# A change to a kernel

A Trainium2 kernel in Tile. Each change is traced through the code before it is run; then its result is given, and at the end why.

## The inputs

From the reference program:

~~~python
D_MODEL = 1024
BATCH = 1
SEQ = 512
DEPTH = 2
N_MIXERS = 2
N_POOL_LAYERS = (DEPTH + 1) // 2
N_ATTN_LAYERS = DEPTH // 2
POOL_WINDOWS = (2, 4, 8, 16)
N_POOL_GROUPS = len(POOL_WINDOWS)
POOL_GC = D_MODEL // N_POOL_GROUPS
HEAD_DIM = 64
N_HEADS = D_MODEL // HEAD_DIM
N_KV_HEADS = 4
N_GROUPS = N_HEADS // N_KV_HEADS
WINDOW = 128
BLOCK = 128
QKV_DIM = (N_HEADS + 2 * N_KV_HEADS) * HEAD_DIM
D_FF = 2816
CONV_W = 3
RMS_EPS = 1e-6
kernel_name = "hybrid_pool_swa_sink_alibi_convffn"
_drawn_inputs = setup_inputs
def setup_inputs(seed: int = 0) -> dict:
    key = jax.random.key(seed)
    ks = jax.random.split(key, 16)
    f32 = jnp.float32
    nrm = lambda k, shape, s: jax.random.normal(k, shape, f32) * s
    return {
        "x": nrm(ks[0], (BATCH, SEQ, D_MODEL), 1.0),
        "pool_w": nrm(ks[1], (N_POOL_LAYERS, N_POOL_GROUPS, POOL_GC, POOL_GC), POOL_GC ** -0.5),
        "pool_b": nrm(ks[2], (N_POOL_LAYERS, N_POOL_GROUPS, POOL_GC), 0.02),
        "pool_scale": 1.0 + nrm(ks[3], (N_POOL_LAYERS, D_MODEL), 0.05),
        "attn_w_qkv": nrm(ks[4], (N_ATTN_LAYERS, D_MODEL, QKV_DIM), D_MODEL ** -0.5),
        "attn_b_qkv": nrm(ks[5], (N_ATTN_LAYERS, QKV_DIM), 0.02),
        "attn_sinks": nrm(ks[6], (N_ATTN_LAYERS, N_HEADS), 0.5),
        "attn_w_o": nrm(ks[7], (N_ATTN_LAYERS, N_HEADS * HEAD_DIM, D_MODEL), (N_HEADS * HEAD_DIM) ** -0.5),
        "norm_mix": 1.0 + nrm(ks[8], (DEPTH, D_MODEL), 0.05),
        "norm_ffn": 1.0 + nrm(ks[9], (DEPTH, D_MODEL), 0.05),
        "ffn_w_in": nrm(ks[10], (DEPTH, D_MODEL, 2 * D_FF), D_MODEL ** -0.5),
        "ffn_conv_w": nrm(ks[11], (DEPTH, CONV_W, 2 * D_FF), CONV_W ** -0.5),
        "ffn_conv_b": nrm(ks[12], (DEPTH, 2 * D_FF), 0.02),
        "ffn_w_out": nrm(ks[13], (DEPTH, D_FF, D_MODEL), D_FF ** -0.5),
        "norm_f": 1.0 + nrm(ks[14], (D_MODEL,), 0.05),
    }
def setup_inputs(seed=0):
    import zlib
    import numpy as np
    out = dict(_drawn_inputs(seed))
    spreads = {}
    factors = {'pool_b': 2.841, 'attn_b_qkv': 4.116, 'attn_sinks': 3.635, 'ffn_conv_b': 3.384}
    for name, (base, spread) in spreads.items():
        noise = np.random.default_rng([zlib.crc32(name.encode()), seed]).standard_normal(out[name].shape)
        drawn = base * np.exp(spread * noise) if base else spread * noise
        out[name] = jnp.asarray(drawn.astype(out[name].dtype))
    for name, factor in factors.items():
        out[name] = (out[name] * factor).astype(out[name].dtype)
    return out
~~~

## The kernel

This version passes the check below. Parts that the changes do not touch are left out, as marked.

~~~python
from contextlib import ExitStack
import concourse.bass as bass
import concourse.tile as tile
from concourse import mybir
from concourse._compat import with_exitstack
from concourse.masks import make_identity
F32 = mybir.dt.float32
F32R = mybir.dt.float32r
I32 = mybir.dt.int32
AF = mybir.ActivationFunctionType
ALU = mybir.AluOpType
AX = mybir.AxisListType
P = 128
D = 1024
S = 512
HS = S // 2
NC = D // P
NT = S // P
SQ = 32
NB = S // SQ
WINDOWS = (2, 4, 8, 16)
BW = P + 16
FF = 2816
NF = FF // P
GROUPS = ((4, True), (4, True), (3, False))
DOWN0 = (3, 3, 4, 4, 4, 4)
PLAIN = 7
SETS = ((2, 2), (2, 2))
HD = 64
NH = 16
NKV = 4
EPS = 1e-6
MASKED = -1.0e32
V_PB = 0
V_PS = V_PB + NC
V_NM = V_PS + NC
V_NFF = V_NM + 2 * NC
V_BQKV = V_NFF + 2 * NC
V_CW = V_BQKV + 12
V_CB = V_CW + 2 * 3 * 2 * NF
V_BV = V_CB + 2 * 2 * NF
V_SINK = V_BV + 256
NV = V_SINK + NH
@with_exitstack
def trunk(ctx: ExitStack, tc: tile.TileContext, x_tok, x_t, vecs, w_pool, w_kq, w_v, w_o, gain, w_in, w_half, w_down, w_end, w_tok, out):
    nc = tc.nc
    V, A, G, T = nc.vector, nc.scalar, nc.gpsimd, nc.tensor
    PSUM = bass.MemoryType.PSUM
    cst = ctx.enter_context(tc.tile_pool(name="cst", bufs=1))
    wp = ctx.enter_context(tc.tile_pool(name="wp", bufs=4))
    xp = ctx.enter_context(tc.tile_pool(name="xp", bufs=NC))
    sm = ctx.enter_context(tc.tile_pool(name="sm", bufs=2))
    def small(pool, n, words, dt=F32, **kw):
        return pool.tile([P, words], dt, **kw)[:, :n]
    pp = ctx.enter_context(tc.tile_pool(name="pp", bufs=1, space=PSUM))
    banks = [pp.tile([P, S], F32, name=f"bank{i}") for i in range(8)]
    rings = {}
    def bank(tag):
        rings[tag].append(rings[tag].pop(0))
        return banks[rings[tag][-1]]
    def mm3(ps, w, x, start, stop, **kw):
        (wh, wl), (xh, xl) = w, x
        T.matmul(ps, lhsT=wh, rhs=xh, start=start, stop=False, **kw)
        T.matmul(ps, lhsT=wh, rhs=xl, start=False, stop=False, **kw)
        T.matmul(ps, lhsT=wl, rhs=xh, start=False, stop=stop, **kw)
    def fetch(src, n, name):
        raw = wp.tile([P, 1024], F32, tag="raw", name=f"{name}_raw", bufs=3)
        nc.sync.dma_start(raw[:, :n], src)
        return raw
    def weights(src, n, name, eng=None, raw=None, step=1024, pin=lambda ins: ins):
        raw = raw or fetch(src, n, name)
        h = wp.tile([P, 1024], F32R, tag="wh", name=f"{name}_h")
        l = wp.tile([P, 1024], F32R, tag="wl", name=f"{name}_l")
        pin(A.activation(h[:, :n], raw[:, :n], AF.Copy))
        for a in range(0, n, step):
            o = slice(a, min(a + step, n))
            (eng or V).tensor_tensor(l[:, o], raw[:, o], h[:, o].bitcast(F32), ALU.subtract)
        return h, l
    def part(w, k, m=P):
        return tuple(t[:, k * m : (k + 1) * m] for t in w)
    def in_weights(layer, j, s, eng=None, raw=None, pin=lambda ins: ins):
        return weights(w_in[layer][j, s], D, f"wi{layer}_{j}_{s}", eng, raw, 256 if eng else 1024, pin)
    pin = tc.keep_in_program_order
    eps = small(cst, 1, 32, name="eps")
    V.memset(eps, EPS)
    def load_root(x, name):
        A.activation(small(sm, 1, 32, tag="root", name=name), x, AF.Sqrt)
    load_root(eps, "root0")
    first = tc.tile_pool(name="first", bufs=1)
    fst = first.__enter__()
    xt = fst.tile([P, NT, D], F32, name="xt")
    for i in range(NT):
        nc.sync.dma_start(xt[:, i, :], x_tok[i * P : (i + 1) * P, :])
    vec = small(cst, NV, -(-NV // 64) * 64, name="vec")
    wpool_raw = [fst.tile([P, 1024], F32, name=f"wpool{g}_raw") for g in range(2)]
    for g in range(2):
        nc.sync.dma_start(wpool_raw[g], w_pool[:, g * 1024 : (g + 1) * 1024])
    nc.sync.dma_start(vec, vecs)
    hp = [xp.tile([P, 2 * S], F32, tag="h", name=f"h{c}", bufs=NC // 2) for c in range(NC // 2)]
    h = [hp[c // 2][:, (c % 2) * S : (c % 2 + 1) * S] for c in range(NC)]
    def col(i):
        return vec[:, i : i + 1]
    ident = cst.tile([P, P], F32, name="ident")
    make_identity(nc, ident)
    rc = small(fst, 16, 64, name="rc")
    for t in range(15):
        V.memset(rc[:, t : t + 1], 1.0 / (t + 1))
    band = fst.tile([P, 8, BW], F32, name="band")
    def edge_copy(g):
        a = WINDOWS[g] - 1
        pin(V.tensor_copy(band[:, 4 + g, a:], band[:, g, a:]))
    for g, w in enumerate(WINDOWS):
        b = band[:, g, :]
        V.memset(b, 1.0 / w)
# ... lines 115 to 120 left out
    groups = cst.tile([P, P], F32, name="groups")
    squares = [ident[:, g * SQ : (g + 1) * SQ] for g in range(P // SQ)]
    G.tensor_tensor(groups[:, :SQ], squares[0], squares[1], ALU.add)
    for q in squares[2:]:
        G.tensor_tensor(groups[:, :SQ], groups[:, :SQ], q, ALU.add)
    for g in range(1, P // SQ):
        G.tensor_copy(groups[:, g * SQ : (g + 1) * SQ], groups[:, :SQ])
    def rsqrt_mean(dst, ssq, n, root=False):
        def tmp(k, dt=F32):
            return small(sm, n, 16, dt, tag=f"rs_{k}", name=f"rs_{k}", bufs=4)
        v = tmp("v")
        y = tmp("y")
        if root:
            pin(A.activation(y, ssq, AF.Sqrt, bias=eps, scale=1.0 / D))
            pin(V.tensor_scalar(v, ssq, -0.5 / D, -0.5 * EPS, ALU.mult, ALU.add))
            pin(V.reciprocal(y, y))
        else:
            V.tensor_scalar(v, ssq, 1.0 / D, EPS, ALU.mult, ALU.add)
            sh = tmp("i", I32)
            V.tensor_scalar(sh, v.bitcast(I32), 1, None, ALU.logical_shift_right)
            V.tensor_scalar(y.bitcast(I32), sh, -1.0, float(0x5F3759DF), ALU.mult, ALU.add)
            V.tensor_scalar(v, v, -0.5, None, ALU.mult)
        t = tmp("t")
        steps = 1 if root else 3
        for it in range(steps):
            z = dst if it == steps - 1 else y
            if n == 1:
                V.scalar_tensor_tensor(t, y, y, v, ALU.mult, ALU.mult)
            else:
                V.tensor_tensor(t, y, y, ALU.mult)
                V.tensor_tensor(t, t, v, ALU.mult)
            V.scalar_tensor_tensor(z, t, 1.5, y, ALU.add, ALU.mult)
    class Norm:
        def __init__(self, name):
            self.name = name
            self.acc = None
        def square(self, c, lo, hi, sq=None):
            sq = sq or sm.tile([P, S], F32, tag="sq", name=f"{self.name}_sq{c}_{lo}")
            A.activation(sq[:, lo:hi], h[c][:, lo:hi], AF.Square)
            return sq
        def add(self, c, lo=0, hi=S, eng=G):
            if self.acc is None:
                self.acc = sm.tile([P, S], F32, tag="sqa", name=f"{self.name}_acc", bufs=1)
                A.activation(self.acc[:, lo:hi], h[c][:, lo:hi], AF.Square)
                return
            sq = self.square(c, lo, hi)
            eng.tensor_tensor(self.acc[:, lo:hi], self.acc[:, lo:hi], sq[:, lo:hi], ALU.add)
        def stats(self, ps, root=False):
            part = small(sm, NB, 32, tag="r", name=f"{self.name}_part")
            V.tensor_reduce(part, self.acc.rearrange("p (b i) -> p b i", i=SQ), AX.X, ALU.add, apply_transpose=True)
            T.matmul(ps[:, :NB], lhsT=groups, rhs=part, start=True, stop=True)
            r = small(sm, NB, 32, tag="r", name=f"{self.name}_r")
            rsqrt_mean(r, ps[:, :NB], NB, root)
            return r
        def spread(self, r):
            wide = sm.tile([P, S], F32, tag="sq", name=f"{self.name}_wide")
            A.activation(wide.rearrange("p (b i) -> p b i", i=SQ), r.unsqueeze(2).to_broadcast([P, NB, SQ]), AF.Copy)
            rb = sm.tile([P, S], F32, tag="rb", name=f"{self.name}_rb", bufs=1)
            V.transpose(rb, wide)
            return rb
    def split_scaled(src, g, name, pin=lambda ins: ins):
        xh = xp.tile([P, S], F32R, tag="xh", name=f"{name}_h")
        xl = xp.tile([P, S], F32R, tag="xl", name=f"{name}_l")
        pin(A.activation(xh, src, AF.Copy, scale=g))
        pin(V.scalar_tensor_tensor(xl, src, g, xh.bitcast(F32), ALU.mult, ALU.subtract))
        return xh, xl
    def pool_mixer(norm, xs, ws):
        r0 = small(fst, NT, 32, name="r0")
        ss0 = small(fst, 2 * NT, 32, name="ss0")
        warm = small(fst, BW, 192, name="warm")
        V.memset(warm, 0.0)
        for i in range(12):
            T.matmul(banks[-1][:, :BW], lhsT=warm[:, :P], rhs=warm, start=True, stop=True)
        for i in range(NT):
            cut = D // 2 if i == 0 else D
            junk = fst.tile([P, D], F32, tag="junk", name=f"junk{i}")
            if cut < D:
                for g in range(2):
                    edge_copy(g)
                pin(
                    V.tensor_tensor_reduce(
                        out=junk[:, cut:],
                        in0=xt[:, i, cut:],
                        in1=xt[:, i, cut:],
                        scale=1.0,
                        scalar=0.0,
                        op0=ALU.mult,
                        op1=ALU.add,
                        accum_out=ss0[:, NT : NT + 1],
                    )
                )
            pin(A.activation(junk[:, :cut], xt[:, i, :cut], AF.Square, accum_out=ss0[:, i : i + 1]))
            if cut < D:
                pin(V.tensor_tensor(ss0[:, i : i + 1], ss0[:, i : i + 1], ss0[:, NT : NT + 1], ALU.add))
            rsqrt_mean(r0[:, i : i + 1], ss0[:, i : i + 1], 1, root=True)
            n = min(BW, S - i * P)
            sband = fst.tile([P, 4, BW], F32, tag="sband", name=f"sband{i}", bufs=2)
            e = 0 if i else 4
            for a, b in ((0, 4),) if i else ((0, 2), (2, 4)):
                if a:
                    for g in (2, 3):
                        edge_copy(g)
                pin(V.tensor_scalar(sband[:, a:b, :n], band[:, e + a : e + b, :n], r0[:, i : i + 1], None, ALU.mult))
            for c in range(NC):
                T.matmul(
                    banks[c][:, i * P : i * P + n],
                    lhsT=xt[:, i, c * P : (c + 1) * P],
                    rhs=sband[:, c // 2, :n],
                    start=(i == 0),
                    stop=(i == NT - 1),
                    skip_group_check=True,
                )
        wpool = []
        def pool_weights(g):
            raw = wpool_raw[g // 2][:, (g % 2) * 512 : (g % 2 + 1) * 512]
            hh = fst.tile([P, 512], F32R, name=f"wpool{g}_h")
            ll = fst.tile([P, 512], F32R, name=f"wpool{g}_l")
            pin(A.activation(hh, raw, AF.Copy))
            pin(V.tensor_tensor(ll, raw, hh.bitcast(F32), ALU.subtract))
            wpool.append((hh, ll))
        pre = [(0, 1), (0, 0), (1, 1), (1, 0)]
        raws = []
        for i, (j, t) in enumerate(pre[:3]):
            if i == 1:
                for c in range(NC):
                    nc.sync.dma_start(h[c], x_t[:, c, :])
            raws.append(fetch(w_in[0][j, t], D, f"wi0_{j}_{t}"))
        bs = small(cst, NC, 64, name="bs")
        pin(V.tensor_tensor(bs, vec[:, V_PB : V_PB + NC], vec[:, V_PS : V_PS + NC], ALU.mult))
        pool_x = {}
        def mixed(c):
            pool_x[c] = split_scaled(banks[c], col(V_NM + c), f"px{c}", pin)
        def early_weights(i):
            ws.append(in_weights(0, *pre[i], G, raws[i] if i < 3 else None, pin))
        def product(c):
            g = c // 2
            ps = bank("ps")
            for k in range(2):
                w = tuple(t[:, k * 256 + (c % 2) * P :][:, :P] for t in wpool[g])
                mm3(ps, w, pool_x[2 * g + k], k == 0, k == 1)
            return ps
        def bias(c):
            pin(A.activation(h[c], h[c], AF.Identity, bias=bs[:, c : c + 1]))
        def total(c):
            pin(V.scalar_tensor_tensor(h[c], ps[c], col(V_PS + c), h[c], ALU.mult, ALU.add))
        def normed(c):
            xs.append(split_scaled(h[c], col(V_NFF + c), f"f0x{c}", pin))
        ps = {}
        order = (
# ... lines 270 to 272 left out
        for step in order.split():
# ... lines 274 to 276 left out
            else:
                {"v": pool_weights, "m": mixed, "b": bias, "t": total, "n": normed, "w": early_weights}[step[0]](c)
    def conv_sum(fp, ps, m, name):
        cw = [col(V_CW + t * 2 * NF + m) for t in range(3)]
        t = fp.tile([P, S], F32, tag="t", name=f"{name}_t", bufs=3)
        A.activation(t, ps, AF.Identity, bias=col(V_CB + m), scale=cw[2])
        V.scalar_tensor_tensor(t[:, 1:], ps[:, : S - 1], cw[1], t[:, 1:], ALU.mult, ALU.add)
        V.scalar_tensor_tensor(t[:, 2:], ps[:, : S - 2], cw[0], t[:, 2:], ALU.mult, ALU.add)
        return t
    def mlp_halves(fp, xs, norm, ws0, after):
        lo, hi = slice(0, HS), slice(HS, S)
        z, gate = [], {}
        th, tl, ys, tv = [], [], [], []
        def gated(j, ps):
            gate[j] = conv_sum(fp, ps, NF + j, f"g{j}")
            A.activation(gate[j], gate[j], AF.Silu)
        def valued(j, ps, ends=None):
            t = conv_sum(fp, ps, j, f"a{j}")
            V.tensor_tensor(t, t, gate.pop(j), ALU.mult)
            if ends is None:
                ended(j, t)
            else:
                ends.append((j, t))
        def ended(j, t):
            own = j < 4 or j >= NF - 4
            zh, zl = (
                fp.tile([P, S], F32R, tag=f"z{k}", name=f"z{j}{k}", bufs=4)
                if own
                else xp.tile([P, S], F32R, tag=f"x{k}", name=f"z{j}{k}")
                for k in "hl"
            )
            A.activation(zh, t, AF.Copy)
            V.tensor_tensor(zl, t, zh.bitcast(F32), ALU.subtract)
            z.append((zh, zl))
        def late(j, s, ps, *ends):
            V.tensor_tensor(ps, ps, rb, ALU.mult)
            (gated if s else valued)(j, ps, *ends)
        def spare(i, name):
            return fp.tile([P, 1024], F32R, tag="vh" if i % 6 < 3 else "vl", name=name, bufs=3)
        def blocks(t):
            return t.rearrange("p (a b) -> p a b", a=2)
        def spread_signs():
            mx, px = (sm.tile([P, S], F32, tag="sq", name=f"{x}x") for x in "mp")
            A.activation(mx[:, lo], rb[:, lo], AF.Copy, scale=-1.0)
            A.activation(mx[:, hi], rb[:, hi], AF.Copy)
            A.activation(px, mx, AF.Copy, scale=-1.0)
            return mx, px
        def split_part(src, p, a, b):
            x, hh, ll = (t.rearrange("p a b -> p (a b)") for t in (src[:, : b - a, :], th[p][:, a:b, :], tl[p][:, a:b, :]))
            A.activation(hh, x, AF.Copy)
            V.tensor_tensor(ll, x, hh.bitcast(F32), ALU.subtract)
        def first_part(p):
            th.append(fp.tile([P, 7, HS], F32R, tag="th", name=f"th{p}", bufs=4))
            tl.append(fp.tile([P, 7, HS], F32R, tag="tl", name=f"tl{p}", bufs=4))
            y = spare(p, f"ty{p}").bitcast(F32).rearrange("p (a b) -> p a b", a=4)
            ys.append(y)
            m2, p2 = (blocks(t) for t in signs)
            V.scalar_tensor_tensor(y[:, 0:4:3, :], blocks(h[p]), col(V_NFF + p), m2, ALU.mult, ALU.mult)
            V.scalar_tensor_tensor(y[:, 1:3, :], blocks(h[p + 4]), col(V_NFF + p + 4), p2, ALU.mult, ALU.mult)
            split_part(y, p, 0, 3)
        def second_part(p):
            y = ys[p]
            v = spare(p + 4, f"tv{p}").bitcast(F32).rearrange("p (a b) -> p a b", a=4)
            tv.append(v)
            V.tensor_tensor(v[:, 0, :], y[:, 3, :], y[:, 2, :], ALU.add)
            V.tensor_tensor(v[:, 1, :], y[:, 3, :], y[:, 0, :], ALU.add)
            V.scalar_tensor_tensor(v[:, 2, :], y[:, 2, :], -1.0, v[:, 1, :], ALU.mult, ALU.subtract)
            V.tensor_tensor(v[:, 3, :], y[:, 1, :], v[:, 2, :], ALU.subtract)
            split_part(v, p, 3, 7)
        def own_split(raw, name, pin=lambda ins: ins):
            x, y = (fp.tile([P, 1024], F32R, tag=f"v{k}", name=f"{name}_{k}", bufs=3) for k in "hl")
            pin(A.activation(x, raw, AF.Copy))
            split_last.append(pin(V.tensor_tensor(y, raw, x.bitcast(F32), ALU.subtract)))
            return x, y
        raws, uw, split_last = {}, {}, []
        us, rs = {}, {}
        def fetch_sums(j):
            src = w_half[j - PLAIN]
            u = us[j] = fp.tile([P, 1024], F32, tag="ur", name=f"uw{j}_u_raw", bufs=2)
            nc.sync.dma_start(blocks(u), src[:, 0:4:2, :])
            pin(G.dma_start(blocks(u), src[:, 2:4, :], accum_op=ALU.add))
        def fetch_rows(j):
            if j > PLAIN:
                rs[j] = wp.tile([P, 1024], F32, tag="raw", name=f"uw{j}_r_raw", bufs=3)
            else:
                rs[j] = fp.tile([P, 1024], F32R, tag="vh", name=f"uw{j}_r_raw", bufs=3).bitcast(F32)
            nc.sync.dma_start(blocks(rs[j]), w_half[j - PLAIN][:, 0:2, :])
        hold, half = [], 4 * P
        def keep():
            hold.append(tuple(wp.tile([P, 1024], F32R, tag=f"w{k}", name=f"uw_hold{len(hold)}_{k}") for k in "hl"))
        def kept(i, cut, raw):
            w = tuple(t[:, cut] for t in hold[i])
            A.activation(w[0], raw, AF.Copy)
            V.tensor_tensor(w[1], raw, w[0].bitcast(F32), ALU.subtract)
            return w
        def first_weights(j):
            if j > PLAIN:
                q = wp.tile([P, 1024], F32, tag="raw", name=f"uw{j}_q_raw", bufs=3)
            else:
                q = sm.tile([P, S], F32, tag="sq", name=f"uw{j}_q_raw")
            nc.sync.dma_start(q[:, :half], w_half[j - PLAIN][:, 3, :])
            raws[j] = q
            uw[j] = kept((j - PLAIN) % 2, slice(0, 1024), rs[j]), own_split(us[j], f"uw{j}_u")
        def add_weights(j):
            n = 4 * P
            u, r = us.pop(j), rs[j]
            G.tensor_tensor(r[:, :n], r[:, :n], u[:, n:], ALU.add)
            G.tensor_tensor(r[:, n:], r[:, n:], r[:, :n], ALU.add)
        def second_weights(j, pin=lambda ins: ins):
            uw[j] += (own_split(rs.pop(j), f"uw{j}_v", pin),)
            return split_last[-1]
        def last_weights(j):
            uw[j] += (kept(2, slice(0, half), raws.pop(j)[:, :half]),)
        def product(out, w, b, t, start=True):
            for p in range(4):
                x = (th[p][:, t, :], tl[p][:, t, :])
                mm3(out, part(w, 4 * b + p), x, start and p == 0, p == 3, skip_group_check=True)
        steps = [(g, m) for g in range(len(DOWN0)) for m in range(NC)]
        down_raw, down_w = {}, {}
        def down_fetch(i):
            if i < len(steps):
                g, m = steps[i]
                n = DOWN0[g] * P
                down_raw[i] = sm.tile([P, S], F32, tag="sq", name=f"wo{g}_{m}_raw")
                nc.sync.dma_start(down_raw[i][:, :n], w_down[g][m])
        def down_split(i):
            if i < len(steps):
                g, m = steps[i]
                n = DOWN0[g] * P
                at, a = (2, half) if i % 3 == 0 else (3, i % 3 * half - half)
                w = kept(at, slice(a, a + n), down_raw.pop(i)[:, :n])
                down_w[i] = [part(w, k) for k in range(DOWN0[g])]
# ... lines 409 to 422 left out
        for c in range(NC):
# ... lines 424 to 426 left out
            sq = norm.square(c, 0, S, fp.tile([P, S], F32, tag="t", name=f"n0_sq{c}", bufs=3))
# ... lines 428 to 430 left out
        def work(n=1, *more):
            for x in range(min(n, len(jobs))):
                f, *args = jobs.pop(0)
                f(*args, *more)
        def load(i):
            if i < len(todo):
                return ws0.pop(0) if ws0 else in_weights(0, *todo[i], G)
        def chunk(i):
            if i == 6:
                rings["ps"][:0] = [6, 7]
            ps = bank("ps")
            jobs.append((late, *todo[i], ps))
            return ps
# ... lines 444 to 448 left out
        for at in range(2, len(todo)):
# ... lines 450 to 452 left out
            for k in range(NC):
                if at == 3 and k == 3:
                    r = norm.stats(bank("aux"), root=True)
                if at == 3 and k == 6:
                    rb = norm.spread(r)
                    signs = spread_signs()
                mm3(ps, part(w, k), xs[k], k == 0, k == NC - 1)
            for x in {3: "01", 4: "01", 5: "01", 6: "01", 7: "21f", 8: "21f", 9: "21", 10: "21gd", 11: "1rd", 12: "ea", 13: "vg"}.get(at, ""):
# ... lines 461 to 469 left out
                elif x == "r":
                    keep()
                    keep()
                    hold.insert(1, None)
                    first_weights(PLAIN)
                    down_split(0)
# ... lines 476 to 485 left out
        FILL = dict(zip(range(PLAIN, NF), (11, 10, 9, 8, 8, 8, 8, 8, 8, 7, 7, 7, 7, 7, 7)))
        fills = down()
        def fill(j, i):
            n = FILL[j]
            for x in range(n * (i + 1) // 4 - n * i // 4):
                next(fills)
        hold.pop(1)
        keep()
        keep()
        hold.insert(1, hold.pop(2))
        ring = rings["ps"]
        rings["aux"] = [ring[1], ring[3]]
        rings["ps"] = [ring[0], ring[2]] + ring[4:]
        last = None
        for j in range(PLAIN, NF):
            R, U, W = uw[j][:3]
            ba, bx = bank("ps"), bank("ps")
            s1, s2 = (fp.tile([P, HS], F32, tag="sn", name=f"sn{j}{i}", bufs=4) for i in range(2))
            s3 = sm.tile([P, S], F32, tag="sqa", name=f"sn{j}2", bufs=1)[:, lo]
            product(ba[:, lo], R, 0, 0)
            sn = A.activation(s1, ba[:, lo], AF.Copy)
            with tc.issue_after(sn.ins), tc.issue_after(summed.ins):
                if last:
# ... lines 509 to 515 left out
                Q = uw.pop(j)[3]
                work()
                fill(j, 0)
                if j + 1 < NF:
                    first_weights(j + 1)
                    add_weights(j + 1)
            product(ba[:, lo], W, 0, 5, False)
            A.activation(s2, ba[:, lo], AF.Copy, scale=-1.0)
            if j + 1 < NF:
                second_weights(j + 1)
            if j + 2 < NF:
                fetch_sums(j + 2)
                fetch_rows(j + 2)
            product(bx[:, lo], R, 1, 1)
            fill(j, 1)
            work()
            product(ba[:, lo], U, 0, 3, False)
            A.activation(s3, ba[:, lo], AF.Copy)
            product(bx[:, hi], U, 1, 4)
            fill(j, 2)
            product(ba[:, lo], Q, 0, 6, False)
            V.tensor_tensor(ba[:, hi], bx[:, hi], s3, ALU.add)
            jobs.append((gated, j, ba))
            work()
            def last(j=j, bx=bx, W=W, s1=s1, s2=s2):
                product(bx[:, hi], W, 1, 2, False)
                V.tensor_tensor(bx[:, lo], bx[:, lo], s1, ALU.subtract)
                V.tensor_tensor(bx[:, hi], s2, bx[:, hi], ALU.subtract)
                jobs.append((valued, j, bx))
            fill(j, 3)
        last()
        work(len(jobs))
        for x in fills:
            pass
    def conv_chunk(fp, layer, ps, rb, m, name):
        u = fp.tile([P, S], F32, tag="u", name=f"{name}_u", bufs=3)
        V.tensor_tensor(u, ps, rb, ALU.mult)
        cw = [col(V_CW + (layer * 3 + t) * 2 * NF + m) for t in range(3)]
        t = fp.tile([P, S], F32, tag="t", name=f"{name}_t", bufs=4)
        A.activation(t, u, AF.Identity, bias=col(V_CB + layer * 2 * NF + m), scale=cw[2])
        V.scalar_tensor_tensor(t[:, 1:], u[:, : S - 1], cw[1], t[:, 1:], ALU.mult, ALU.add)
        V.scalar_tensor_tensor(t[:, 2:], u[:, : S - 2], cw[0], t[:, 2:], ALU.mult, ALU.add)
        return t
    def mlp_in(fp, layer, xs, norm, ws0, z, turns):
        pairs = [k for n, k in GROUPS for _ in range(n)]
        todo = [(j, s) for j in range(NF) for s in (1, 0)]
        together = 4 if ws0 is None else 2
        groups = [todo[i : i + together] for i in range(0, 4, together)] + [[t] for t in todo[4:]]
        conv, pend, r, rb, y = [None, None], [], None, None, None
        def load(group):
            return [ws0.pop(0) if ws0 else in_weights(layer, j, s) for j, s in group]
        stops, first = set(), 0
        for n, sums in GROUPS:
            first += 2 * n
            stops.add(min(first - 1 + sums, NF - 1))
        ahead = load(groups[0])
        for i, group in enumerate(groups):
            ws, ahead = ahead or load(group), None
            pss = [bank("ps") for j, s in group]
            for k in range(NC):
                for w, ps in zip(ws, pss):
                    mm3(ps, part(w, k), xs[k], k == 0, k == NC - 1)
            pend += zip(group, pss)
            j, s = group[-1]
            if s == 1 or j not in stops:
                ahead = load(groups[i + 1])
            if rb is None:
                if len(pend) < 4:
                    continue
                if r is None:
                    r = norm.stats(bank("aux"))
                    continue
                rb = norm.spread(r)
            for (j, s), ps in pend:
                conv[s] = conv_chunk(fp, layer, ps, rb, s * NF + j, f"c{layer}_{j}_{s}")
                if s == 1:
                    A.activation(conv[1], conv[1], AF.Silu)
                    continue
                e, odd = divmod(j, 2)
                if not odd:
                    y = fp.tile([P, 8, HS], F32, tag="y", name=f"y{layer}_{e}", bufs=1)
                    zh = fp.tile([P, 7, HS], F32R, tag="zh", name=f"zh{layer}_{e}", bufs=5)
                    zl = fp.tile([P, 7, HS], F32R, tag="zl", name=f"zl{layer}_{e}", bufs=5)
                    z.append((zh, zl))
                o = y[:, 2 * odd : 2 * odd + 2, :].rearrange("p a b -> p (a b)")
                V.tensor_tensor(o, conv[0], conv[1], ALU.mult)
                if pairs[e]:
                    if not odd:
                        split_sum(y, z[e], 0, 0, 1, -1.0 if layer else 1.0)
                    elif layer:
                        V.tensor_tensor(y[:, 4:6, :], y[:, 0:2, :], y[:, 1:4:2, :], ALU.subtract)
                        V.tensor_tensor(y[:, 6, :], y[:, 4, :], y[:, 3, :], ALU.add)
                        V.tensor_tensor(y[:, 7, :], y[:, 2, :], y[:, 6, :], ALU.subtract)
                        split_sum(y, z[e], 2, 1, 6)
                    else:
                        V.tensor_tensor(y[:, 4:6, :], y[:, 1:4:2, :], y[:, 0:2, :], ALU.subtract)
                        V.tensor_tensor(y[:, 6, :], y[:, 4, :], y[:, 3, :], ALU.subtract)
                        V.tensor_tensor(y[:, 7, :], y[:, 6, :], y[:, 2, :], ALU.add)
                        split_sum(y, z[e], 2, 1, 6)
                else:
                    split_sum(y, z[e], 2 * odd, 2 * odd, 2)
                if s == 0:
                    yield j
            pend = []
            next(turns, None)
    def split_sum(y, z, i, o, n, sign=1.0):
        src = y[:, i : i + n, :].rearrange("p a b -> p (a b)")
        h, l = (t[:, o : o + n, :].rearrange("p a b -> p (a b)") for t in z)
        A.activation(h, src, AF.Copy, scale=sign)
        if sign == 1.0:
            V.tensor_tensor(l, src, h.bitcast(F32), ALU.subtract)
        else:
            V.scalar_tensor_tensor(l, src, sign, h.bitcast(F32), ALU.mult, ALU.subtract)
    def plain(z):
        res = []
        for zp in z:
            for a in (0, 2):
                res.append(tuple(t[:, a : a + 2, :].rearrange("p a b -> p (a b)") for t in zp))
        return res
    def mlp(fp, xs, norm):
        z, ht = [], []
        up = mlp_in(fp, 1, xs, norm, None, z, turned(fp, ht))
        done, first = 0, 0
        for g, (n, sums) in enumerate(GROUPS):
            upto = first + 2 * n
            while done < min(upto + sums, NF):
                done = next(up) + 1
            zg = z[first // 2 : upto // 2]
            if sums:
                mlp_tokens(g, zg, ht)
            first = upto
        return plain(zg), ht
    def turned(fp, ht):
        for j in range(NT):
            ht.append(fp.tile([P, D], F32, tag="ht", name=f"ht{j}", bufs=NT))
            for a in range(2):
                ps = bank("aux")
                for c in range(4):
                    T.transpose(ps[:, c * P : (c + 1) * P], h[4 * a + c][:, j * P : (j + 1) * P], ident)
                A.activation(ht[j][:, a * S : (a + 1) * S], ps, AF.Copy)
                yield
    def mlp_tokens(g, z, ht):
        sets = [(sum(SETS[g][:i]), sum(SETS[g][: i + 1])) for i in range(len(SETS[g]))]
        raws, banks_of = {}, {}
        where = {"a11": 0, "a12": 1, "a22": 3}
        def raw_tile(kind, s, tag):
            t = xp if tag == "h" else wp
            return t.tile([P, 1024], F32, tag=tag, name=f"wt{g}_{s}_{kind}_raw", bufs=NC // 2 if tag == "h" else 3)
        def fetch_sum(kind, s, b0, b1):
            src = w_tok[g][s]
            r = raws[kind, s] = raw_tile(kind, s, "h")
            n = src.shape[2]
            nc.sync.dma_start(r[:, :n], src[:, b0, :])
            pin(G.dma_start(r[:, :n], src[:, b1, :], accum_op=ALU.add))
        def split(kind, s):
            n = (sets[s][1] - sets[s][0]) * S
            if kind in where:
                raws[kind, s] = raw_tile(kind, s, "h" if kind == "a11" else "raw")
                nc.sync.dma_start(raws[kind, s][:, :n], w_tok[g][s][:, where[kind], :])
                if kind == "a11":
                    fetch_sum("s1", s, 2, 3)
            w = weights(None, n, f"wt{g}_{s}_{kind}", raw=raws[kind, s])
            if kind == "s1":
                r = raws["s2", s] = raws["a11", s]
                G.tensor_tensor(r[:, :n], r[:, :n], raws["s1", s][:, :n], ALU.add)
# ... lines 681 to 686 left out
        KINDS = {"a11": (0, "alpha"), "s1": (3, "x"), "s2": (5, "alpha"), "a12": (1, "f"), "s3": (4, "alpha"), "s4": (2, "x"), "a22": (6, "alpha")}
        every = range(len(sets))
        steps = [(k, s) for k in KINDS for s in every]
        AHEAD = 2
        todo = list(steps)
        ws = {}
        def ready(upto):
            while todo and len(ws) < upto:
                x = todo.pop(0)
                ws[x] = split(*x)
        ready(AHEAD)
        alpha = [bank("alpha") for q in range(2)]
        for kind, s in steps:
            ready(len(ws) + 1)
            t, name = KINDS[kind]
            if (name, 0) not in banks_of:
                for q in range(2):
                    banks_of[name, q] = alpha[q] if name == "alpha" else bank("ps")
            first = kind in ("a11", "s1", "a12")
            lo, hi = sets[s]
            for q in range(2):
# ... lines 708 to 712 left out
                if s == every[-1]:
# ... lines 714 to 721 left out
                    }[kind]
                    o = ht[tok][:, half * S : (half + 1) * S]
                    V.tensor_tensor(o, o, ps, op)
    def mlp_end(fp, z, ht):
        KEEP = 3
        n = len(z)
        acc = banks[6:] + [banks[i] for i in rings["ps"]]
        r = small(fp, NT, 32, name="r3", bufs=1)
        ss = small(fp, 2 * NT, 32, name="ss3", bufs=1)
        def products(t, a, w, k):
            zx = tuple(x[:, t * P : (t + 1) * P] for x in z[k])
            mm3(acc[2 * t + a], zx, part(w, a, S), k == 0, k == n - 1)
        w = []
        for k in range(n):
            w.append(weights(w_end[k], D, f"we{k}"))
            for t in range(NT if k < n - KEEP else 0):
                for a in range(2):
                    products(t, a, w[k], k)
            if k == 1:
                t = small(fp, 1, 32, name="root1_in", bufs=1)
                A.activation(t, z[-1][0][:, :1].bitcast(F32), AF.Square)
                load_root(t, "root1")
        tiles = [(t, a) for t in range(NT) for a in range(2)]
        hg, mid = {}, {}
        def tiny(name):
            return small(sm, 1, 16, tag=f"rs_{name}", name=f"rs_{name}", bufs=4)
        def gather(t, a):
            x = ht[t][:, a * S : (a + 1) * S]
            pin(V.tensor_tensor(x, x, acc[2 * t + a], ALU.add))
            junk = sm.tile([P, S], F32, tag="sq", name=f"n3_sq{t}{a}")
            pin(A.activation(junk, x, AF.Square, accum_out=ss[:, 2 * t + a : 2 * t + a + 1]))
        def gained(t, a, eng):
            hg[t, a] = xp.tile([P, S], F32, tag="xl", name=f"hg{t}{a}")
            x = ht[t][:, a * S : (a + 1) * S]
            pin(eng.tensor_tensor(hg[t, a], x, gainb[:, a * S : (a + 1) * S], ALU.mult))
        def half(t):
            v, e = mid[t] = tiny("v"), tiny("y")
            s0 = ss[:, 2 * t : 2 * t + 1]
            pin(V.tensor_scalar(v, s0, -0.5 / D, -0.5 * EPS, ALU.mult, ALU.add))
            pin(V.tensor_scalar(e, s0, 1.0 / D, EPS, ALU.mult, ALU.add))
        def root(t):
            v, e = mid[t]
            s1 = ss[:, 2 * t + 1 : 2 * t + 2]
            pin(A.activation(e, s1, AF.Sqrt, bias=e, scale=1.0 / D))
            pin(V.scalar_tensor_tensor(v, s1, -0.5 / D, v, ALU.mult, ALU.add))
            pin(V.reciprocal(e, e))
        def newton(t):
            v, e = mid[t]
            x = tiny("t")
            pin(V.scalar_tensor_tensor(x, e, e, v, ALU.mult, ALU.mult))
            pin(V.scalar_tensor_tensor(r[:, t : t + 1], x, 1.5, e, ALU.add, ALU.mult))
        def store(t, halves=(0, 1)):
            for a in halves:
                o = xp.tile([P, S], F32, tag="xh", name=f"o{t}{a}")
                if (t, a) not in hg:
                    x, g = ht[t][:, a * S : (a + 1) * S], gainb[:, a * S : (a + 1) * S]
                    pin(V.scalar_tensor_tensor(o, x, r[:, t : t + 1], g, ALU.mult, ALU.mult))
                elif a or t == NT - 1:
                    pin(A.activation(o, hg[t, a], AF.Copy, scale=r[:, t : t + 1]))
                else:
                    pin(V.tensor_scalar(o, hg[t, a], r[:, t : t + 1], None, ALU.mult))
                queue = A if t == NT - 1 and not a else nc.sync
                queue.dma_start(out[t * P : (t + 1) * P, a * S : (a + 1) * S], o)
# ... lines 785 to 808 left out
    def after0(m):
        xs1.append(split_scaled(h[m], col(V_NM + NC + m), f"ax{m}"))
        norm1.add(m)
    rings.update(ps=[0, 1, 2, 3, 4, 5], aux=[6, 7])
# ... lines 813 to 815 left out
    with tc.tile_pool(name="fp0", bufs=2) as fp:
        mlp_halves(fp, xs0, norm0, ws0, after0)
    rings.update(t=[6, 7], s=[2, 3, 4], pj=[5, 0], av=[1])
    with tc.tile_pool(name="ap", bufs=2) as ap:
        dist = ap.tile([P, 2 * P], F32, name="dist", bufs=1)
# ... lines 821 to 829 left out
        vh = ap.tile([P, NT, 9 * HD], F32R, name="vh", bufs=1)
        vl = ap.tile([P, NT, 9 * HD], F32R, name="vl", bufs=1)
# ... lines 832 to 835 left out
        def query_weights(i):
            return weights(w_kq[i], D, f"kq{i}", G if i > 4 else V, step=256 if i > 4 else 1024)
        def proj(i, ps, ks=range(NC), w=None):
            w = w or query_weights(i)
            for k in ks:
                mm3(ps, part(w, k), xs1[k], k == 0, k == NC - 1)
            return w
# ... lines 843 to 852 left out
        rb = norm1.spread(r)
# ... lines 854 to 864 left out
        for c in range(2):
            u = ap.tile([P, S], F32, name=f"ku{c}", bufs=1)
            V.tensor_tensor(u, kps[c], rb, ALU.mult)
            ku.append(u)
        def keys(n):
            src = slice((n % 2) * HD, (n % 2 + 1) * HD)
            dst = slice((1 - n % 2) * HD, (2 - n % 2) * HD)
            u = ku[n // 2]
            kh = ap.tile([P, S], F32R, tag="kh", name=f"kh{n}")
            kl = ap.tile([P, S], F32R, tag="kl", name=f"kl{n}")
            b = col(V_BQKV + 8 + n // 2)[src]
            A.activation(kh[src], u[src], AF.Identity, bias=b)
            V.scalar_tensor_tensor(kl[src], u[src], b, kh[src].bitcast(F32), ALU.add, ALU.subtract)
            A.activation(kh[dst], u[src], AF.Identity, bias=b)
            V.tensor_copy(kl[dst], kl[src].bitcast(F32))
            return kh, kl
        def queries(c, ps):
            u = ps
            V.scalar_tensor_tensor(u, ps, qs[:, c : c + 1], rb, ALU.mult, ALU.mult)
            res = []
            for par in range(2):
                src = slice(par * HD, (par + 1) * HD)
                dst = slice((1 - par) * HD, (2 - par) * HD)
                t = ap.tile([P, S], F32R, tag="q", name=f"q{c}_{par}", bufs=8)
                b = bqs[src, c : c + 1]
                A.activation(t[src], u[src], AF.Identity, bias=b)
                V.scalar_tensor_tensor(t[dst], u[src], b, t[src].bitcast(F32), ALU.add, ALU.subtract)
                res.append(t)
            return res
        key = {0: keys(0)}
        q = {0: queries(0, qps)}
        qps = bank("pj")
        proj(3, qps)
        next_w = [query_weights(4)]
        for j in range(NT):
            ps = vps[j // 2][:, (j % 2) * 256 : (j % 2 + 1) * 256]
            vv = ap.tile([P, 256], F32, tag="vv", name=f"vv{j}", bufs=1)
            V.scalar_tensor_tensor(vv, ps, rt[:, j : j + 1], vec[:, V_BV : V_BV + 256], ALU.mult, ALU.add)
            dh, dl = (t[:, j, : 8 * HD].rearrange("p (n z d) -> p n z d", n=4, z=2)[:, :, 1, :] for t in (vh, vl))
            v4 = vv.rearrange("p (n d) -> p n d", n=4)
            A.activation(dh, v4, AF.Copy)
            V.tensor_tensor(dl, v4, dh.bitcast(F32), ALU.subtract)
        q[1] = queries(1, qps)
        oh = ap.tile([P, NC, S], F32R, name="oh", bufs=1)
        ol = ap.tile([P, NC, S], F32R, name="ol", bufs=1)
        wo_w, wo_ps = {}, {}
        def fill_q(c):
            st = {}
            for k in range(NC):
                if k == 0:
                    st["ps"] = bank("pj")
                    st["w"] = next_w.pop()
                proj(2 + c, st["ps"], [k], st["w"])
                if k == NC // 2 and c < NC - 1:
                    next_w.append(query_weights(3 + c))
                if k == NC - 1:
                    q[c] = queries(c, st["ps"])
                yield
        def wo_steps(m, ks):
            for k in ks:
                mm3(wo_ps[m], part(wo_w[m], k), (oh[:, k, :], ol[:, k, :]), k == 0, k == NC - 1)
                yield
        def fill_wo(m, tag, ks):
            if m not in wo_w:
                wo_w[m] = weights(w_o[m], D, f"wo{m}", G if m < 4 else V, step=256 if m < 4 else 1024)
                wo_ps[m] = bank(tag)
            yield from wo_steps(m, ks)
        def work():
            for c in range(2, NC):
                for _ in fill_q(c):
                    yield 0
            for m, ks in ((0, range(4)), (1, range(4)), (0, range(4, 6)), (1, range(4, 6))):
                yield 2 * ks.stop
                for _ in fill_wo(m, "pj", ks):
                    yield 2 * ks.stop
            for m in range(2, 4):
                yield NU
                for _ in fill_wo(m, "s", range(6)):
                    yield NU
        units = [(n, b) for n in range(NKV) for b in range(NT)]
        NU = len(units)
        todo = work()
        need, done = [0], [0]
        def fill(upto, have):
            while done[0] < upto and need[0] <= have:
                need[0] = next(todo, 100)
                done[0] += 1
        def scores(n, b):
            w = P if b == 0 else 2 * P
            neg = small(ap, 4, 32, tag="neg", name=f"neg{n}{b}", bufs=3)
            den = small(ap, 4, 16, tag="den", name=f"den{n}{b}", bufs=3)
            sink = nsink[:, 4 * n : 4 * n + 4]
            kk = max(b - 1, 0) * P
            sc = []
            for pr in range(2):
                ps = bank("s")
                st = ap.tile([P, 2, 2 * P + 32], F32, tag="sc", name=f"sc{n}{b}{pr}", bufs=6)
                G.tensor_copy(st[:, :, w], sink[:, 2 * pr : 2 * pr + 2])
                for par in range(2):
                    o = ps[:, par * 256 : par * 256 + 256]
                    qt = q[2 * n + pr][par][:, b * P : (b + 1) * P]
                    for x, kt in enumerate(key[n]):
                        T.matmul(o, lhsT=qt, rhs=kt[:, kk : kk + 256], start=x == 0, stop=x == 1)
                for par in range(2):
                    i = 2 * pr + par
                    V.tensor_tensor_reduce(
                        out=st[:, par, :w],
                        in0=ps[:, par * 256 : par * 256 + w],
                        in1=dist[:, 2 * P - w :],
                        scale=-slopes[4 * n + i],
                        scalar=sink[:, i : i + 1],
                        op0=ALU.add,
                        op1=ALU.min,
                        accum_out=neg[:, i : i + 1],
                    )
                sc.append(st)
            for i in range(4):
                t = sc[i // 2][:, i % 2, : w + 1]
                A.activation(t, t, AF.Exp, bias=neg[:, i : i + 1], scale=-1.0, accum_out=den[:, i : i + 1])
            V.reciprocal(den, den)
            for i in range(4):
                t = sc[i // 2][:, i % 2, :w]
                G.tensor_scalar(t, t, den[:, i : i + 1], 1.0, ALU.mult, ALU.mult)
            return sc
        def transposed(n, b, sc):
            pt = []
            for kb in range(1 if b == 0 else 2):
                ps = bank("t")
                for i in range(4):
                    T.transpose(ps[:, i * P : (i + 1) * P], sc[i // 2][:, i % 2, kb * P : (kb + 1) * P], ident)
                th = ap.tile([P, S], F32R, tag="th", name=f"th{n}{b}{kb}", bufs=4)
                tl = ap.tile([P, S], F32R, tag="tl", name=f"tl{n}{b}{kb}", bufs=4)
                A.activation(th, ps, AF.Copy)
                V.tensor_tensor(tl, ps, th.bitcast(F32), ALU.subtract)
                pt.append((th, tl))
            return pt
        def weighted(n, b, pt):
            ps = bank("av")[:, : 2 * P]
            steps = [(kb, par) for kb in range(len(pt)) for par in range(2)]
            for i, (kb, par) in enumerate(steps):
                j = b - len(pt) + 1 + kb
                c0 = (2 * n + 1) * HD - par * HD
# ... lines 1007 to 1010 left out
            dh, dl = (t[:, 2 * n : 2 * n + 2, b * P : (b + 1) * P] for t in (oh, ol))
            A.activation(dh, p2, AF.Copy)
            V.tensor_tensor(dl, p2, dh.bitcast(F32), ALU.subtract)
        RATE, AHEAD = 3.4, 8
# ... lines 1015 to 1033 left out
        for m in range(NC):
            for _ in fill_wo(m, "t", range(6, NC) if m in wo_w else range(NC)):
                pass
            V.tensor_tensor(h[m], wo_ps[m], h[m], ALU.add)
            xs2.append(split_scaled(h[m], col(V_NFF + NC + m), f"f1x{m}"))
            norm2.add(m)
    with tc.tile_pool(name="fp1", bufs=2) as fp:
        rings.update(ps=[5, 0, 1, 2, 3, 4], aux=[6, 7], alpha=[6, 7])
        gainb = fp.tile([P, D], F32, name="gainb", bufs=1)
        nc.sync.dma_start(gainb, gain)
        mlp_end(fp, *mlp(fp, xs2, norm2))
def kernel(**inputs):
# ... lines 1046 to 1049 left out
    def cols(v):
        v = v.reshape(-1, v.shape[-1] // P, P)
        return v.transpose(2, 0, 1).reshape(P, -1)
# ... lines 1053 to 1067 left out
    def tiles(w, k, m):
        n = w.shape[1] // m
        return w.reshape(k, P, n, m).transpose(2, 1, 0, 3).reshape(n, P, k * m)
# ... lines 1071 to 1107 left out
    args = {k: nc.dram_tensor(k, v.shape, mybir.dt.from_np(v.dtype), kind="ExternalInput").ap() for k, v in arrays.items()}
# ... lines 1109 to 1113 left out
    out = nc.dram_tensor("out", (S, D), F32, kind="ExternalOutput").ap()
# ... lines 1115 to 1119 left out
~~~

## The check

Each version is built for the chip and then run in the instruction-level simulator with its race detector on. The run must end, and the outputs must be finite and agree with the reference within bounds. A version can fail by a data race, a semaphore race, a deadlock, NaN or inf, wrong values, a read of memory that it has not written, or a refusal by the build. The simulator fills memory that was never written with NaN and refuses most reads of bytes that still belong to an earlier tile. Tile gives a tile its slot at its first write; tiles of one tag take their slots in the order in which the code first writes them, while other ready work may be reordered; a deadlock over slots is found when the kernel is built.

## Change 1, to the kernel above

~~~diff
--- before.py
+++ after.py
@@ -17,6 +17,7 @@
 NC = D // P
 NT = S // P
 SQ = 32
+TURN = 8
 NB = S // SQ
 WINDOWS = (2, 4, 8, 16)
 BW = P + 16
@@ -547,14 +548,14 @@
         work(len(jobs))
         for x in fills:
             pass
+    taps = []
     def conv_chunk(fp, layer, ps, rb, m, name):
-        u = fp.tile([P, S], F32, tag="u", name=f"{name}_u", bufs=3)
-        V.tensor_tensor(u, ps, rb, ALU.mult)
+        V.tensor_tensor(ps, ps, rb, ALU.mult)
         cw = [col(V_CW + (layer * 3 + t) * 2 * NF + m) for t in range(3)]
         t = fp.tile([P, S], F32, tag="t", name=f"{name}_t", bufs=4)
-        A.activation(t, u, AF.Identity, bias=col(V_CB + layer * 2 * NF + m), scale=cw[2])
-        V.scalar_tensor_tensor(t[:, 1:], u[:, : S - 1], cw[1], t[:, 1:], ALU.mult, ALU.add)
-        V.scalar_tensor_tensor(t[:, 2:], u[:, : S - 2], cw[0], t[:, 2:], ALU.mult, ALU.add)
+        taps.append(A.activation(t, ps, AF.Identity, bias=col(V_CB + layer * 2 * NF + m), scale=cw[2]))
+        V.scalar_tensor_tensor(t[:, 1:], ps[:, : S - 1], cw[1], t[:, 1:], ALU.mult, ALU.add)
+        V.scalar_tensor_tensor(t[:, 2:], ps[:, : S - 2], cw[0], t[:, 2:], ALU.mult, ALU.add)
         return t
     def mlp_in(fp, layer, xs, norm, ws0, z, turns):
         pairs = [k for n, k in GROUPS for _ in range(n)]
@@ -617,7 +618,9 @@
                 if s == 0:
                     yield j
             pend = []
-            next(turns, None)
+            if i > TURN:
+                with tc.issue_after(taps[-1].ins):
+                    next(turns, None)
     def split_sum(y, z, i, o, n, sign=1.0):
         src = y[:, i : i + n, :].rearrange("p a b -> p (a b)")
         h, l = (t[:, o : o + n, :].rearrange("p a b -> p (a b)") for t in z)
@@ -646,14 +649,22 @@
             first = upto
         return plain(zg), ht
     def turned(fp, ht):
-        for j in range(NT):
-            ht.append(fp.tile([P, D], F32, tag="ht", name=f"ht{j}", bufs=NT))
-            for a in range(2):
-                ps = bank("aux")
-                for c in range(4):
-                    T.transpose(ps[:, c * P : (c + 1) * P], h[4 * a + c][:, j * P : (j + 1) * P], ident)
-                A.activation(ht[j][:, a * S : (a + 1) * S], ps, AF.Copy)
-                yield
+        whole = fp.tile([P, NT, NC, P], F32, name="ht", bufs=1)
+        ht.extend(whole[:, j].rearrange("p c i -> p (c i)") for j in range(NT))
+        G4 = P // SQ
+        moves = [(g, q) for g in range(G4) for q in range(G4)]
+        for e in range(NC // 2):
+            V.transpose(hp[e], hp[e])
+            x = hp[e].rearrange("p (c j q i) -> p c j q i", c=2, j=NT, q=G4)
+            for n, (g, q) in enumerate(moves):
+                src, dst = slice(g * SQ, (g + 1) * SQ), slice(q * SQ, (q + 1) * SQ)
+                A.activation(
+                    whole[dst, :, 2 * e : 2 * e + 2, g * SQ : (g + 1) * SQ].rearrange("p j c i -> p c j i"),
+                    x[src, :, :, q, :],
+                    AF.Copy,
+                )
+                if n in (5, 10, 15):
+                    yield
     def mlp_tokens(g, z, ht):
         sets = [(sum(SETS[g][:i]), sum(SETS[g][: i + 1])) for i in range(len(SETS[g]))]
         raws, banks_of = {}, {}
~~~

### Trace

1. Hunks in the diff's order.
 - `TURN = 8`: a new constant.
 - `conv_chunk`: tag `u` of `fp` (3 slots of 2 KiB) goes. The product with `rb` is written over the PSUM bank `ps`, and the taps read `ps`. The list `taps` collects the ScalarE instructions.
 - `mlp_in`: `next(turns, None)` now runs only when `i > TURN`, inside `tc.issue_after(taps[-1].ins)`.
 - `turned`: four `ht` tiles of 4 KiB become one tile `whole` `[P, 4, 8, 128]`. TensorE transposes through the `aux` banks become an in-place `V.transpose` of `hp[e]` plus 16 ScalarE copies per `e`, with three yields per `e`.

2. `conv_chunk`. `V.tensor_tensor(ps, ps, rb, ALU.mult)` has one PSUM input (`ps`), one SBUF input (`rb`) and an fp32 PSUM output. The Trainium skill (PSUM) allows VectorE one tensor input from PSUM and 4-byte writes there, so the form is legal. The two `scalar_tensor_tensor` calls also take one PSUM input, with `t` in SBUF. The bank now stays busy through two more reads. The ring `ps=[5, 0, 1, 2, 3, 4]` has six banks, group 0 holds four and group 1 a fifth, and each bank's next `start=True` matmul has tracked dependencies on those reads. No line makes these reads need a later bank, so this part closes.

3. `taps[-1]`. The first pass with `i > 8` is `i = 9`, and `conv_chunk` has run since `i = 1`, so the list is filled. The edge points backward in program order, from new copies to an older ScalarE instruction, so by itself it makes no cycle.

4. Index algebra of `turned`. `hp[e]` holds channel blocks `c = 2e, 2e+1` on partitions, with 512 tokens each on the free axis. VectorE transposes 32×32 blocks. Afterwards partition `32g+t`, column `c*512 + j*128 + q*32 + i` holds channel `32g+i` of token `j*128 + 32q + t`. The copy sends it to partition `32q+t`, `whole[., j, 2e+c, 32g+i]`. That is the token-major place wanted, and `ht[j]` is `whole[:, j]` flattened to 1024. Both operands are `[32, 2, 4, 32]`, starting at quadrant boundaries, with later dims stepping inside the partition. Does transposing in place damage a block? The Trainium skill does not say. Nothing in the verdict below needs that answer.

5. Space: `whole` is 4·8·128·4 = 16384 bytes, the same as four `ht` tiles of 4096, and 6 KiB of `u` is gone. This closes.

6. Does anything later need the untransposed `h`? `norm2.add(m)` and `split_scaled(h[m], ...)` were written before `fp1` opens, and dependencies make the transpose wait for them. The printed tail reads `ht` instead of `h`.

7. Trip count of `next(turns)`. In layer 1 `ws0` is None, so `together` is 4: `groups[0]` holds four entries and `groups[i]` is `todo[i+3]` for i = 1 to 40. At i = 0 `pend` has 4, `r` is made, and `continue` follows. At i = 1 `rb` is made and chunks for j = 0, 1 and the gate of 2 are processed. From then on the `s == 0` entry of j falls at i = 2j − 2, and `yield j` fires there before `next(turns, None)` of the same i.

8. When is `ht` first used? In `mlp`, group 0 has n = 4, `upto = 8`, `sums` True. The loop `while done < min(upto + sums, NF)` stops when `done` is 9, so at `yield 8`, which is i = 14. `mlp_tokens(0, zg, ht)` is then traced while `up` is suspended at i = 14.

9. How far is `turned` by then? The guarded calls so far are i = 9, 10, 11, 12, 13: five calls. Call 1 runs e = 0 to n = 5; call 2 to n = 10; call 3 to n = 15. Call 4 transposes `hp[1]` and copies to n = 5; call 5 goes to n = 10. Still untraced are e = 1, n = 11 to 15, and all of e = 2 and e = 3. The old generator had 8 yields and was called from i = 1, so with 13 calls it had finished. The new one needs twelve calls, i = 9 to 20, and ends well after i = 14.

10. What does `mlp_tokens(0)` do to `whole`? Its printed tail is `o = ht[tok][:, half * S : (half + 1) * S]` and `V.tensor_tensor(o, o, ps, op)`, under `if s == every[-1]`. The lines choosing `tok` and `half` are left out. Half 1 is channels 512 to 1023, from e = 2 and 3, which has no write yet; half 0 lacks the last five copies of e = 1. These copies span all four j and both `c`, so they overlap every `ht[tok]` half 0. Either half thus takes an add before its late copies, which would then overwrite sums. That is already a fault: an unwritten read or a lost addition.

11. Does it reach execution? The same function allocates `raw_tile(kind, s, "h")` in `xp` under tag `h` with `bufs` `NC // 2` = 4. That tag's four slots belong to `hp[0]` to `hp[3]`. Order of first writes in `mlp_tokens(0)`: `ready(AHEAD)` splits ("a11", 0), which takes one `h` tile for a11 and one for s1 through `fetch_sum`; then ("a11", 1) takes two more. The first three of these tiles need three of the four `hp` tiles released.

12. When is a tile released? Its release depends on all its accessors. `hp[2]` and `hp[3]` still have their transpose and 32 copies to come, traced only after `mlp_tokens(0)` returns. `hp[1]` has five copies to come. At that point only `hp[0]` can be released, so the second `h` tile already lacks a slot until the late copies run.

13. Can the late copies run ahead? The scheduler may reorder ready work, so this must be tested. The copies of e = 2 write channels 512 to 767 of every token, inside half 1; those of e = 1 write inside half 0. Each add traced earlier on an overlapping `o` reads and writes it, so the copies wait for that add (WAR and WAW). Every add sits under `s == every[-1]`, i.e. s = 1, and its first possible kind is ("a11", 1), whose weights need the third `h` tile. So: add waits for product, product waits for the a11 tile of s = 1, the tile waits for slots behind `hp[1]` and `hp[2]`, and their release waits for copies that wait for the add. The circle closes for half 0 through `hp[1]` and for half 1 through `hp[2]` and `hp[3]`, whichever half the unseen lines pick first.

14. Could unseen lines drain `turned`? The generator is passed inline as `turned(fp, ht)` to `mlp_in` and has no other name, so the left-out lines of `mlp_tokens` cannot advance it.

15. Ranking. The slot cycle is certain and is met when the kernel is built, before the simulator could see the unwritten part of `whole` or wrong sums. The in-place transpose and the PSUM rewrite are not the deciding points. Forecast: a deadlock over the slots of tag `h`, with an unwritten read as the runner-up.

Verdict before the run: it deadlocks (chance of passing: 3 in 100).

### Result

The version deadlocked.

~~~text
DeadlockException: Deadlock detected!
Tile wt0_1_a22_raw_6585 (needed by I-6586, InstDMACopy from kernel.py::685) is waiting for a slot of tag 'raw' of pool 'wp' (bufs=3); all of that tag's slots are held by wt0_0_a12_raw_6459, wt0_0_a22_raw_6567, wt0_1_a12_raw_6478.
Tile wt0_0_s1_raw_6367 (needed by I-6368, InstDMACopy from kernel.py::679) is waiting for a slot of tag 'h' of pool 'xp' (bufs=4); all of that tag's slots are held by h1_97, h2_98, h3_99, wt0_0_a11_raw_6365.
If the tiles on a line above must be live at the same time, raise bufs= for their tag or give some of them another tag.
  line 1126, in kernel: with tile.TileContext(nc) as tc:
~~~

## Trying a fix

Steps 9 to 13 found this: `h1_97`, `h2_98` and `h3_99` still await late copies, so `wt0_0_s1_raw_6367` finds no `h` slot beside `wt0_0_a11_raw_6365`; the `raw` line follows. Five calls precede i = 14; one yield per `e` needs four.

~~~diff
--- before.py
+++ after.py
@@ -664,5 +664,5 @@
                     AF.Copy,
                 )
-                if n in (5, 10, 15):
+                if n == 15:
                     yield
     def mlp_tokens(g, z, ht):
~~~

Calls at i = 9 to 12 now each trace one transpose and its 16 copies, so all four `hp` tiles have their last access before `mlp_tokens(0)` at i = 14, with one call to spare. No add then precedes a copy, and the slots of tag `h` can be released. Space is unchanged. The risk left is what the deadlock hid: the in-place `V.transpose` over 1024 columns, and the quadrant-crossing copies, whose indices close in the trace. Chance of passing: 86 in 100.

The patched version stopped with an error in the simulator.

~~~text
RuntimeError: this transposing instruction writes a block's results over that block's input or a later one's, which is refused. Write the output to bytes that the input does not cover.
~~~

### A second try, on top of the first

The first patch removed the deadlock, and a second fault that it hid now shows: the simulator refuses a transposing instruction that writes over its own input. That is `V.transpose(hp[e], hp[e])`, a line of the change, where all 1024 columns are input and output at once. The other printed one, `V.transpose(rb, wide)`, has separate tiles. Step 4 had left this question open. A repair has to give the transposed blocks other bytes and let the copies read those. Tag `u` of `fp`, which the change dropped, had 3 slots of 2 KiB; one 4 KiB tile per `e` with `bufs=1` fits in those 6 KiB. Its slot passes on once the 16 copies of one `e` have read it, and nothing traced before them waits for the next `e`.

~~~diff
--- before.py
+++ after.py
@@ -655,6 +655,7 @@
         moves = [(g, q) for g in range(G4) for q in range(G4)]
         for e in range(NC // 2):
-            V.transpose(hp[e], hp[e])
-            x = hp[e].rearrange("p (c j q i) -> p c j q i", c=2, j=NT, q=G4)
+            u = fp.tile([P, 2 * S], F32, tag="u", name=f"turn{e}", bufs=1)
+            V.transpose(u, hp[e])
+            x = u.rearrange("p (c j q i) -> p c j q i", c=2, j=NT, q=G4)
             for n, (g, q) in enumerate(moves):
                 src, dst = slice(g * SQ, (g + 1) * SQ), slice(q * SQ, (q + 1) * SQ)
~~~

Output and input are now separate tiles, as in `V.transpose(rb, wide)`, so the refusal goes. The index algebra is the same, since `x` has the same shape. `hp[e]` is last read by its transpose, so tag `h` is free no later than before. New demand is 4 KiB against 6 KiB dropped. The single slot only makes each transpose wait for older copies. What remains is a fault in the copies or later, not reached by the last run. Chance of passing: 90 in 100.

The patched version passed the check.

The run confirms the separate output tile and the copies' indices, with all copies traced before `mlp_tokens(0)`; the patched version was not run on a chip. It cures both faults. The extra wait of each transpose on older copies comes from one `u` slot and was not tested against two. It gives up the transpose in place and the spread over twelve calls. `TURN` and the PSUM product stay; neither was run alone. No further printed place needs mending.

## Why change 1 failed

By the message and the code, a slot is freed after its tile's last accessor, so that accessor must not have to wait for work that needs the same slot; here the late copies wait for adds whose weights need slots of tag `h`. Before the change, eight yields fitted in thirteen calls.

The second rule comes from the simulator's message, here for `hp[e]` in SBUF: when a transposing instruction works on an SBUF tile, its output must stay off the input of its own block and of later ones. The TensorE transposes kept it by writing to `aux` banks.

On a chip. The build stops while the instructions are being ordered, so no program exists and nothing reaches a chip.

The trace in hindsight. The forecast of a deadlock over tag `h` was right. Steps 9 to 13 decided it. Recounted, the five calls before i = 14, the twelve needed, the five missing copies of e = 1 and the 32 for `hp[2]` and `hp[3]` together hold.

Step 2 miscounts one thing: after the multiply the bank is read by the `A.activation` and by both `scalar_tensor_tensor` calls, so it stays busy through three more reads, not two. The forecast does not rest on that count.

Steps 10 and 13 rest on left-out lines for `tok`, `half` and the products; the message confirms the slot holders but does not print the add in the cycle. The `raw` wait was not foreseen; it is likely the same stall, further along.

Step 4 left the in-place transpose open, and it was a second fault, refused once the kernel could be built. The PSUM product of step 2 passed as part of the patched version. The adds that would read `whole` before its late copies never ran; the patched version traces all the copies first.

To carry over. When a generator that makes the last reads of tiles is delayed or given more yields, count its calls up to the point where the next user of that tag's slots is traced. Check too whether the leftover work must wait on instructions that need those slots. In a blockwise transpose of an SBUF tile, keep each block's output off the input of that block and of later ones; a separate output tile is enough.
